# A change to a kernel

A Trainium2 kernel in raw Bass. Each change is traced through the code before it is run; then its result is given, and at the end why.

## The inputs

From the reference program:

~~~python
D_MODEL = 1024
BATCH = 1
SEQ = 256
DEPTH = 2
N_Q_HEADS = 16
N_KV_HEADS = 2
HEAD_DIM = 64
WINDOW = 128
ATT_BLOCK = 128
GLA_HEADS = 4
GLA_DK = 128
GLA_DV = 256
GLA_RANK = 16
GLA_GATE_NORMALIZER = 16.0
GLA_CHUNK = 16
D_FF = 2816
N_MOD = 9
EPS = 1e-6
ATT_Q_W = N_Q_HEADS * HEAD_DIM
ATT_KV_W = N_KV_HEADS * HEAD_DIM
GLA_K_W = GLA_HEADS * GLA_DK
GLA_V_W = GLA_HEADS * GLA_DV
IN_SPLIT_SIZES = (ATT_Q_W, ATT_KV_W, ATT_KV_W, GLA_K_W, GLA_K_W, GLA_V_W, GLA_RANK, GLA_V_W, D_MODEL, D_MODEL)
IN_COLS = ATT_Q_W + 2 * ATT_KV_W + 2 * GLA_K_W + 2 * GLA_V_W + GLA_RANK + 2 * D_MODEL
kernel_name = 'hybrid_swa_gla_macaron_adaln'
_drawn_inputs = setup_inputs
def setup_inputs(seed: int = 0) -> dict:
    key = jax.random.key(seed)
    ks = jax.random.split(key, 20)
    def w(k, shape, fan_in, gain=1.0):
        return jax.random.normal(k, shape, jnp.float32) * (gain * fan_in ** -0.5)
    def norm_gain(k, shape):
        return 1.0 + 0.02 * jax.random.normal(k, shape, jnp.float32)
    L = DEPTH
    return {
        'x': jax.random.normal(ks[0], (BATCH, SEQ, D_MODEL), jnp.float32),
        'c': jax.random.normal(ks[1], (BATCH, D_MODEL), jnp.float32),
        'ada_w': w(ks[2], (L, D_MODEL, N_MOD * D_MODEL), D_MODEL, 0.5),
        'ada_b': 0.02 * jax.random.normal(ks[3], (L, N_MOD * D_MODEL), jnp.float32),
        'norm1': norm_gain(ks[4], (L, D_MODEL)),
        'ffn1_w_in': w(ks[5], (L, D_MODEL, 2 * D_FF), D_MODEL),
        'ffn1_w_out': w(ks[6], (L, D_FF, D_MODEL), D_FF),
        'norm_mix': norm_gain(ks[7], (L, D_MODEL)),
        'mix_w_in': w(ks[8], (L, D_MODEL, IN_COLS), D_MODEL),
        'attn_sinks': jax.random.normal(ks[9], (L, N_Q_HEADS), jnp.float32),
        'gla_w_gate': w(ks[10], (L, GLA_RANK, GLA_K_W), GLA_RANK),
        'gla_b_gate': 0.1 * jax.random.normal(ks[11], (L, GLA_K_W), jnp.float32),
        'gla_out_norm': norm_gain(ks[12], (L, GLA_DV)),
        'mix_w_out': w(ks[13], (L, D_MODEL, D_MODEL), D_MODEL),
        'norm2': norm_gain(ks[14], (L, D_MODEL)),
        'ffn2_w_in': w(ks[15], (L, D_MODEL, 2 * D_FF), D_MODEL),
        'ffn2_w_out': w(ks[16], (L, D_FF, D_MODEL), D_FF),
        'final_norm': norm_gain(ks[17], (D_MODEL,)),
    }
def setup_inputs(seed=0):
    import zlib
    import numpy as np
    out = dict(_drawn_inputs(seed))
    spreads = {}
    factors = {'norm1': 8.0,
     'norm_mix': 8.0,
     'attn_sinks': 64.0,
     'gla_b_gate': 7.801,
     'gla_out_norm': 8.0,
     'norm2': 8.0,
     'final_norm': 8.115}
    for name, (base, spread) in spreads.items():
        noise = np.random.default_rng([zlib.crc32(name.encode()), seed]).standard_normal(out[name].shape)
        drawn = base * np.exp(spread * noise) if base else spread * noise
        out[name] = __import__('jax').numpy.asarray(drawn.astype(out[name].dtype))
    for name, factor in factors.items():
        out[name] = (out[name] * factor).astype(out[name].dtype)
    return out
~~~

## The kernel

This version passes the check below. Parts that the changes do not touch are left out, as marked.

~~~python
from contextlib import ExitStack
import concourse.bass as bass
from concourse import mybir
F32 = mybir.dt.float32
F32R = mybir.dt.float32r
I32 = mybir.dt.int32
ALU = mybir.AluOpType
ACT = mybir.ActivationFunctionType
AX_X = mybir.AxisListType.X
P = 128
L = 2
D = 1024
KD = D // P
SEQ = 256
T = SEQ // P
D_FF = 2816
FC = 256
NJ = D_FF // FC
HEADS, DH, GROUP = 16, 64, 8
GH, DK, DV, RANK = 4, 128, 256, 16
CH = 16
NC = P // CH
EPS = 1e-6
MASKED = -1e30
RSQRT_SEED = float(0x5F3759DF)
UNIT = 2048
KA = 4
QKV0 = RANK + 2 * 128
N_CHUNK = 13
MIX_UNITS = 2 * N_CHUNK + KD // 2
NS = 3
MQ = MIX_UNITS // NS
FFN_UNITS = (NJ, NJ, NJ - 1)
NSEQ = [2 * n + MQ for n in FFN_UNITS]
ADA_W = 3 * D
C_VB0, C_LKV, C_Q, C_VB1, C_KB, C_QB, C_R, C_GB, C_GA = 0, 1, 2, 4, 5, 6, 7, 9, 11
TRANSPOSED = (C_KB, C_QB, C_Q, C_Q + 1)
HEAD_ORDER = [0, 1, 2, 3, 8, 9, 10, 11, 4, 5, 6, 7, 12, 13, 14, 15]
ADA_AT = ((0, 0), (2, 2), (4, 4), (6, 7), (9, 9), (11, 12), (14, 15), (17, 18))
SPLIT_FIRST = (5, 11, 21, 22)
def mix_plan():
    steps = {
        4: [("gate_z",)], 5: [("gate_log",)], 11: [("gate_exp",), ("ks_diff", 0)], 12: [("k_turn",), ("ks_mul", 0)],
        13: [("q_exp",), ("state",)], 18: [("lin_rms", 0)],
        22: [("lin_norm", 0), ("lin_rms", 1), ("lin_norm", 1)],
    }
    for r in range(4):
        for at, what in ((14, "a"), (15, "o")):
# ... lines 49 to 56 left out
    split_lo = {u: [("split_lo", u + NS - 1)] for u in range(22)}
    split_lo[22] = [("split_lo", 24), ("split_lo", 25)]
# ... lines 59 to 83 left out
PLAN = mix_plan()
class Signal:
    def __init__(self, sem, per_layer, before=0, by=1):
        self.sem, self.per_layer, self.before, self.by = sem, per_layer, before, by
    def at(self, layer, n):
        return layer * (self.per_layer * self.by) + (n + self.before) * self.by
class Chain:
    def __init__(self, engine, sem, per_layer):
        self.engine, self.sem, self.per_layer = engine, sem, per_layer
        self.before, self.start, self.n = 0, 0, 0
    def enter(self, layer):
        self.before = self.n
        self.start, self.n = layer * self.per_layer + self.before, 0
    def leave(self):
        assert self.n == self.per_layer, (self.n, self.per_layer)
        self.start, self.n = L * self.per_layer + self.before, 0
    def link(self, ins):
        self.n += 1
        ins.then_inc(self.sem, 1)
        self.engine.wait_ge(self.sem, self.start + self.n)
NEWTON_THREES = (3.0, 12.0, 768.0)
NEWTON_SCALE = 2.0 ** 26
ACT_CHAIN, DVE_CHAIN = 2, 108
def trunk(nc, x_in, cond_in, stream0, stream1, stream2, w_last, ada_first, ada_w, ada_bias, gains, sinks, gate_w, gate_b,
          gla_gain, final_gain, out):
    w_stream = (stream0, stream1, stream2)
    with ExitStack() as ctx:
        def sb(name, shape, dt=F32):
            return ctx.enter_context(nc.sbuf_tensor(name, shape, dt))
        def signal(name, per_layer, before=0, by=1):
            return Signal(ctx.enter_context(nc.semaphore(name)), per_layer, before, by)
        w_raw = [sb(f"w_raw{s}", [P, UNIT]) for s in range(NS)]
        w_hi = [sb(f"w_hi{s}", [P, UNIT], F32R) for s in range(NS)]
        w_lo = [sb(f"w_lo{s}", [P, UNIT], F32R) for s in range(NS)]
# ... lines 118 to 136 left out
        gla_gain_row = sb("gla_gain_row", [P, DV])
        att_mask = sb("att_mask", [P, 3 * P])
        gla_mask = sb("gla_mask", [P, P])
        with ExitStack() as ffn_ctx:
            silu_g = ffn_ctx.enter_context(nc.sbuf_tensor("silu_g", [P, T, FC], F32))
            hidden = ffn_ctx.enter_context(nc.sbuf_tensor("hidden", [P, T, FC], F32))
            hid_hi = ffn_ctx.enter_context(nc.sbuf_tensor("hid_hi", [P, 2, SEQ], F32R))
            hid_lo = ffn_ctx.enter_context(nc.sbuf_tensor("hid_lo", [P, 2, SEQ], F32R))
            last_raw = ffn_ctx.enter_context(nc.sbuf_tensor("last_raw", [P, UNIT], F32))
            last_hi = ffn_ctx.enter_context(nc.sbuf_tensor("last_hi", [P, UNIT], F32R))
            last_lo = ffn_ctx.enter_context(nc.sbuf_tensor("last_lo", [P, UNIT], F32R))
        with ExitStack() as first_ctx:
            ada_stage = [first_ctx.enter_context(nc.sbuf_tensor(f"ada_stage{k}", [P, 2 * D], F32)) for k in range(KD)]
            diag = [first_ctx.enter_context(nc.sbuf_tensor(f"diag{t}", [P, P], F32)) for t in range(T)]
# ... lines 151 to 156 left out
        w_gates = sb("w_gates", [P, T, D])
# ... lines 158 to 176 left out
        ps = ctx.enter_context(nc.psum_tensor("ps", [P, 8, 512], F32))
        SUMS, HID, Y = 3, 2, 4
        SCORES, TURNED, LIN = 4, 5, 6
        HID_PARTS = NJ + 2
        const_in = signal("const_in", 0, by=16)
        stage_in = [signal(f"stage_in{k}", 0, by=16) for k in range(KD)]
        raw_in = [signal(f"raw_in{s}", NSEQ[s], by=16) for s in range(NS)]
        last_in = signal("last_in", 2, by=16)
        ada_in = signal("ada_in", 3 * KD, by=16)
        seeded = [signal(f"seeded{m}", 3, by=16) for m in range(3)]
        layer_in = signal("layer_in", 4, by=16)
        out_sent = signal("out_sent", 0, by=16)
        made = signal("made", 0)
        acc_cleared = signal("acc_cleared", 3)
        keys_cleared = signal("keys_cleared", 0)
        cond_ready = signal("cond_ready", 0)
        hi_done = [signal(f"hi_done{s}", NSEQ[s]) for s in range(NS)]
        half_hi_done = signal("half_hi_done", 2)
        last_hi_done = signal("last_hi_done", 2)
        squared = signal("squared", 3 * T)
        h_mod_act = signal("h_mod_act", 3 * T)
        h_hi_done = signal("h_hi_done", 3 * T * 2)
        silu_done = signal("silu_done", 2 * NJ * T)
        hid_hi_done = signal("hid_hi_done", 2 * HID_PARTS)
        gate_row_done = signal("gate_row_done", 6)
        act_chain = ctx.enter_context(nc.semaphore("act_chain"))
# ... lines 203 to 228 left out
        dve_chain = ctx.enter_context(nc.semaphore("dve_chain"))
# ... lines 230 to 237 left out
        th_used = signal("th_used", 6)
# ... lines 239 to 261 left out
        FFN1, MIX, FFN2 = range(3)
        q0 = {FFN1: [0, 0, 0], MIX: list(FFN_UNITS), FFN2: [n + MQ for n in FFN_UNITS]}
        ffn_no = {FFN1: 0, FFN2: 1}
        MADE = 9
        CONSTS = 4
        def bank_of(c):
            return 2 * (c % 2)
        def flat(ap):
            return ap.rearrange("p a b -> p (a b)")
        def chunk_done(engine, layer, c):
            u = 2 * c + 1
            engine.wait_ge(used[u % NS].sem, used[u % NS].at(layer, q0[MIX][u % NS] + u // NS + 1))
        def hid_no(f, j, t=1):
            if isinstance(j, int) and j == 0:
                return f * HID_PARTS + 1 + t
            if isinstance(j, int) and j == NJ - 1:
                return f * HID_PARTS + NJ + 1 + t
            return f * HID_PARTS + j + 2
        def hid_bank(j, t):
            return ps[:, 1 if (j, t) == (0, 0) else HID, :].rearrange("p (k i) -> p k i", k=2)[:, :, t * P:(t + 1) * P]
        def half_of(buf, t, half):
            return buf[:, half * KA:(half + 1) * KA, t * P:(t + 1) * P]
        def as_tiles(ap):
            return ap.rearrange("p (k i) -> p k i", i=P)
        block = ctx.enter_context(nc.Block())
        @block.sync
        def _(sp):
            sp.dma_start(cond[:, :], cond_in).then_inc(const_in.sem, 16)
            sp.dma_start(gain_cols[:, :, :], gains).then_inc(const_in.sem, 16)
            sp.dma_start(x[:, :, :], x_in).then_inc(const_in.sem, 16)
            sp.wait_ge(first_cleared.sem, 1)
            sp.dma_start(ada_acc[0:1, 1:3, :], ada_bias[0:1, 1:3, :]).then_inc(const_in.sem, 16)
            for k in range(KD):
                sp.dma_start(ada_stage[k][:, :], ada_first[k]).then_inc(stage_in[k].sem, 16)
            def load(s, layer, q):
                sp.wait_ge(lo_done[s].sem, lo_done[s].at(layer, q))
                sp.dma_start(w_raw[s][:, :], w_stream[s][bass.ds(layer * NSEQ[s] + q, 1)].rearrange("a p n -> p (a n)"))\
                    .then_inc(raw_in[s].sem, 16)
            def load_ada(layer, n):
                sp.wait_ge(ada_used.sem, ada_used.at(layer, n))
                sp.dma_start(ada_raw[:, :], ada_w[bass.ds(layer * (3 * KD) + n, 1)].rearrange("a p n -> p (a n)"))\
                    .then_inc(ada_in.sem, 16)
            def ffn(layer, stage):
                q = q0[stage]
                for s in range(NS):
                    load(s, layer, q[s])
                load(0, layer, q[0] + 1)
                load(1, layer, q[1] + 1)
                load_ada(layer, stage * KD)
                with sp.Fori(1, KD) as j:
                    load(0, layer, q[0] + 1 + j)
                    load(1, layer, q[1] + 1 + j)
                    load(2, layer, q[2] + j)
                    load_ada(layer, stage * KD + j)
                sp.dma_start(last_raw[:, :], w_last[bass.ds(layer * 2 + ffn_no[stage], 1)]
                             .rearrange("a p n -> p (a n)")).then_inc(last_in.sem, 16)
                with sp.Fori(KD, NJ - 1) as j:
                    load(0, layer, q[0] + 1 + j)
                    load(1, layer, q[1] + 1 + j)
                    load(2, layer, q[2] + j)
            with sp.Fori(0, L) as layer:
                ffn(layer, FFN1)
                for dst, src in ((sink_rows, sinks), (gate_weight, gate_w), (gate_bias, gate_b), (gla_gain_row, gla_gain)):
                    sp.dma_start(dst[:, :], src[bass.ds(layer, 1)].rearrange("a p n -> p (a n)"))\
                        .then_inc(layer_in.sem, 16)
                for u in range(2 * NS - 1):
                    load(u % NS, layer, q0[MIX][u % NS] + u // NS)
                load_ada(layer, MIX * KD)
                for what, *arg in PLAN:
                    if what == "split_lo" and arg[0] + NS < MIX_UNITS:
                        u = arg[0] + NS
                        load(u % NS, layer, q0[MIX][u % NS] + u // NS)
                    elif what == "ada" and 2 in arg[1] and arg[0] + 1 < KD:
                        load_ada(layer, MIX * KD + arg[0] + 1)
                ffn(layer, FFN2)
            for s in (0, 1):
                load(s, L, 0)
            sp.wait_ge(ada_used.sem, ada_used.at(L, 0))
            sp.dma_start(ada_raw[:, 0:D], final_gain).then_inc(const_in.sem, 16)
            for t in range(T):
                sp.wait_ge(final_done.sem, t + 1)
                sp.dma_start(out[t * P:(t + 1) * P, :], xn[:, t, :]).then_inc(out_sent.sem, 16)
            sp.wait_ge(out_sent.sem, T * 16)
        @block.gpsimd
        def _(pool):
            def seed(n):
                pool.memset(ada_acc[:, :, :], 0.0).then_inc(acc_cleared.sem, 1)
                pool.wait_ge(acc_cleared.sem, n)
                for m in range(3):
                    pool.dma_start(ada_acc[0:1, m, :], ada_bias[n:n + 1, m, :]).then_inc(seeded[m].sem, 16)
            pool.memset(ident[:, :], 0.0).then_inc(made.sem, 1)
            pool.memset(ones[:, :], 1.0).then_inc(made.sem, 1)
            pool.memset(att_mask[:, :], 0.0).then_inc(made.sem, 1)
            pool.memset(gla_mask[:, :], 1.0).then_inc(made.sem, 1)
            pool.wait_ge(made.sem, 4)
            pool.affine_select(out=ident[:, :], in_=ident[:, :], compare_op=ALU.not_equal, fill=1.0, base=0,
                               pattern=[[-1, P]], channel_multiplier=1).then_inc(made.sem, 1)
            pool.affine_select(out=att_mask[:, 0:P], in_=att_mask[:, 0:P], compare_op=ALU.is_gt, fill=MASKED,
                               base=0, pattern=[[1, P]], channel_multiplier=-1).then_inc(made.sem, 1)
            for i in (1, 2):
                pool.affine_select(out=att_mask[:, i * P:(i + 1) * P], in_=att_mask[:, i * P:(i + 1) * P],
                                   compare_op=ALU.is_ge, fill=MASKED, base=0, pattern=[[-1, P]],
                                   channel_multiplier=1).then_inc(made.sem, 1)
            pool.affine_select(out=gla_mask[:, :], in_=gla_mask[:, :], compare_op=ALU.is_ge, fill=0.0, base=0,
                               pattern=[[1, P]], channel_multiplier=-1).then_inc(made.sem, 1)
            pool.wait_ge(stage_used.sem, KD)
            pool.memset(k_scaled[:, :, :, :], 0.0).then_inc(keys_cleared.sem, 1)
            for n in range(3 * L):
                pool.wait_ge(cols_sum.sem, cols_sum.at(0, n))
                seed(n + 1)
        @block.scalar
        def _(act):
            chain = Chain(act, act_chain, ACT_CHAIN)
            def split_hi(s, layer, q):
                act.wait_ge(raw_in[s].sem, raw_in[s].at(layer, q + 1))
                act.wait_ge(used[s].sem, used[s].at(layer, q))
                act.activation(w_hi[s][:, :], w_raw[s][:, :], ACT.Copy).then_inc(hi_done[s].sem, 1)
            def square(layer, n, t):
                act.wait_ge(x_ready.sem, x_ready.at(layer, (n - 1) * T + t + 1))
                act.activation(xn[:, t, :], x[:, t, :], ACT.Square, accum_out=sum_sq[:, t:t + 1])\
                    .then_inc(squared.sem, 1)
            def prepare(layer, n, t):
                act.wait_ge(x_tr.sem, x_tr.at(layer, (n * T + t) * 2 + 2))
                act.wait_ge(mods_ready.sem, mods_ready.at(layer, n))
                for half, mod in enumerate((h_mod_dve, h_mod_act)):
                    for k in range(KA + 2 * half, KA + 2 * half + 2):
                        last = act.activation(xn[:, t, k * P:(k + 1) * P],
                                              ps[:, 2 * t + 1, (k - KA) * P:(k - KA + 1) * P], ACT.Identity,
                                              bias=mod_shift[:, k:k + 1], scale=mod_scale[:, k:k + 1])
                    if half == 1:
                        last.then_inc(h_mod_act.sem, 1)
                    act.wait_ge(mod.sem, mod.at(layer, n * T + t + 1))
                    act.activation(half_of(h_hi, t, half), as_tiles(xn[:, t, half * 512:(half + 1) * 512]), ACT.Copy)\
                        .then_inc(h_hi_done.sem, 1)
            def gate_half(layer, stage, half):
                act.wait_ge(gate_sum.sem, gate_sum.at(layer, 2 * stage + half + 1))
                act.activation(gate_row[:, half * 512:(half + 1) * 512], ps[:, SUMS, :], ACT.Copy,
                               scale=1.0 if stage == MIX else 0.5).then_inc(gate_row_done.sem, 1)
            def ffn(layer, stage):
                q, f = q0[stage], ffn_no[stage]
                def hid_part(j):
                    act.wait_ge(hid_tr.sem, hid_tr.at(layer, hid_no(f, j)))
                    act.wait_ge(used[2].sem, used[2].at(layer, q[2] + j))
                    act.activation(flat(hid_hi[:, :, :]), ps[:, HID, :], ACT.Copy).then_inc(hid_hi_done.sem, 1)
                def hid_tile(j, t):
                    act.wait_ge(hid_tr.sem, hid_tr.at(layer, hid_no(f, j, t)))
                    if j and t == 0:
                        act.wait_ge(down_t0.sem, down_t0.at(layer, f + 1))
                    elif j:
                        act.wait_ge(used[2].sem, used[2].at(layer, q[2] + NJ - 1))
                    act.activation(hid_hi[:, :, t * P:(t + 1) * P], hid_bank(j, t), ACT.Copy)\
                        .then_inc(hid_hi_done.sem, 1)
                def silu(j, t, first=False):
                    if t == 0:
                        act.wait_ge(gu0_done.sem, gu0_done.at(layer, f * NJ + j + 1))
                    else:
                        act.wait_ge(used[1].sem, used[1].at(layer, q[1] + j + 1))
                    if not first:
                        act.wait_ge(hidden_done.sem, hidden_done.at(layer, (f * NJ + j) * T + t + 1 - T))
                    act.activation(silu_g[:, t, :], ps[:, t, 0:FC], ACT.Silu).then_inc(silu_done.sem, 1)
# ... lines 422 to 428 left out
                for half, done in enumerate((half_hi_done, hi_done[0])):
                    cols = slice(half * UNIT // 2, (half + 1) * UNIT // 2)
                    act.activation(w_hi[0][:, cols], w_raw[0][:, cols], ACT.Copy).then_inc(done.sem, 1)
                silu(0, 1, first=True)
                split_hi(1, layer, q[1] + 1)
                def step(j):
                    split_hi(0, layer, q[0] + j + 1)
                    for t in range(T):
                        silu(j, t)
                    split_hi(1, layer, q[1] + j + 1)
                    split_hi(2, layer, q[2] + j)
# ... lines 440 to 444 left out
                act.wait_ge(last_in.sem, last_in.at(layer, f + 1))
                act.activation(last_hi[:, :], last_raw[:, :], ACT.Copy).then_inc(last_hi_done.sem, 1)
                gate_half(layer, stage, 0)
                hid_part(NJ - 2)
                split_hi(0, layer, q[0] + NJ)
                for t in range(T):
                    silu(NJ - 1, t)
                split_hi(1, layer, q[1] + NJ)
                hid_tile(NJ - 1, 0)
                gate_half(layer, stage, 1)
                square(layer, stage + 1, 0)
                hid_tile(NJ - 1, 1)
                if stage == FFN1:
                    split_hi(2, layer, q[2] + NJ - 1)
                prepare(layer, stage + 1, 0)
            def mix(layer):
                square(layer, MIX, 1)
                prepare(layer, MIX, 1)
                for what, *arg in PLAN:
                    if what == "split_hi":
                        u = arg[0]
                        split_hi(u % NS, layer, q0[MIX][u % NS] + u // NS)
                    elif what == "evac":
                        c, b = arg[0], bank_of(arg[0])
                        if c == C_QB:
                            continue
                        chunk_done(act, layer, c)
                        if c == C_LKV:
                            act.activation(lr_t[0:RANK], ps[0:RANK, b, 0:SEQ], ACT.Copy)
                            act.activation(k_t[:, :], ps[:, b, SEQ:2 * SEQ], ACT.Copy)
                            act.activation(flat(v_att[:, :, :]), ps[:, b + 1, 0:SEQ], ACT.Copy).then_inc(evac_act.sem, 1)
                        elif c == C_KB:
                            act.activation(flat(kb_t[:, :, :]), flat(ps[:, b:b + 2, :]), ACT.Copy)\
# ... lines 478 to 482 left out
                        elif c in (C_VB0, C_VB1):
                            o = 0 if c == C_VB0 else 512
                            act.activation(vb[:, :, o:o + 512], ps[:, b:b + 2, :], ACT.Copy).then_inc(evac_act.sem, 1)
                        else:
                            n = c - C_R
                            if n:
                                act.wait_ge(th_used.sem, th_used.at(layer, n))
                            else:
                                act.wait_ge(q_ready.sem, q_ready.at(layer, 1))
# ... lines 492 to 507 left out
                    elif what == "k_turn":
                        act.wait_ge(k_state_tr.sem, k_state_tr.at(layer, 1))
                        act.activation(k_state_t[:, :], ps[:, LIN, :], ACT.Copy).then_inc(k_state_t_done.sem, 1)
                    elif what == "state":
                        act.wait_ge(state_mm.sem, state_mm.at(layer, 1))
                        act.activation(state[:, :], flat(ps[:, LIN:LIN + 2, :]), ACT.Copy).then_inc(state_done.sem, 1)
                    elif what == "ks_diff":
                        act.wait_ge(ks_diff.sem, ks_diff.at(layer, arg[0] + 1))
# ... lines 516 to 531 left out
                    elif what == "head":
# ... lines 533 to 540 left out
                        if 2 <= i:
                            h = HEAD_ORDER[i - 2]
                            act.wait_ge(turned.sem, turned.at(layer, i))
                            act.activation(xn[:, :, h * DH:(h + 1) * DH],
                                           ps[:, TURNED, 3 * P:4 * P].rearrange("p (t d) -> p t d", t=T),
                                           ACT.Copy).then_inc(att_out.sem, 1)
                        if 1 <= i <= HEADS:
                            act.wait_ge(turned.sem, turned.at(layer, i))
# ... lines 549 to 575 left out
                chain.enter(layer)
                ffn(layer, FFN1)
                mix(layer)
                ffn(layer, FFN2)
            chain.leave()
            square(L, 0, 1)
        @block.vector
        def _(dve):
            chain = Chain(dve, dve_chain, DVE_CHAIN)
            def split_lo(s, layer, q):
                dve.wait_ge(hi_done[s].sem, hi_done[s].at(layer, q + 1))
                dve.tensor_tensor(w_lo[s][:, :], w_raw[s][:, :], w_hi[s][:, :].bitcast(F32), ALU.subtract)\
                    .then_inc(lo_done[s].sem, 1)
            def rsqrt(y, v, tmp, sums, width):
                chain.link(dve.tensor_scalar(v, sums, 1.0 / width, EPS, ALU.mult, ALU.add))
                chain.link(dve.tensor_scalar(y.bitcast(I32), v.bitcast(I32), -0.5, RSQRT_SEED, ALU.mult, ALU.add))
                for n in range(3):
                    chain.link(dve.scalar_tensor_tensor(out=tmp, in0=y, scalar=-0.5, in1=y, op0=ALU.mult, op1=ALU.mult))
                    chain.link(dve.tensor_tensor(tmp, tmp, v, ALU.mult))
                    last = dve.scalar_tensor_tensor(out=y, in0=tmp, scalar=1.5, in1=y, op0=ALU.add, op1=ALU.mult)
                    if n < 2:
                        chain.link(last)
                return last
            def norm(layer, n, t):
                v, y = newton[:, 0, t:t + 1], rstd[:, t:t + 1]
                r = newton[:, 1, t:t + 1]
                dve.wait_ge(squared.sem, squared.at(layer, n * T + t + 1))
                chain.link(dve.tensor_scalar(v, sum_sq[:, t:t + 1], NEWTON_SCALE / D, NEWTON_SCALE * EPS,
                                             ALU.mult, ALU.add))
                chain.link(dve.tensor_scalar(y.bitcast(I32), v.bitcast(I32), -0.5, RSQRT_SEED - 2.0 ** 31,
                                             ALU.mult, ALU.add))
                for three in NEWTON_THREES:
                    chain.link(dve.scalar_tensor_tensor(out=r, in0=y, scalar=y, in1=v, op0=ALU.mult, op1=ALU.mult))
                    chain.link(dve.scalar_tensor_tensor(out=y, in0=r, scalar=three, in1=y, op0=ALU.subtract,
                                                        op1=ALU.mult))
            def norm_diag(layer, n, t):
                norm(layer, n, t)
                dve.tensor_scalar(diag[t][:, :], ident[:, :], rstd[:, t:t + 1], None, ALU.mult)\
                    .then_inc(diag_done.sem, 1)
            def prepare(layer, n, t):
                dve.wait_ge(mods_ready.sem, mods_ready.at(layer, n))
                dve.wait_ge(x_tr.sem, x_tr.at(layer, (n * T + t) * 2 + 1))
                for k in range(KA):
                    last = dve.tensor_scalar(xn[:, t, k * P:(k + 1) * P], ps[:, 2 * t, k * P:(k + 1) * P],
                                             mod_scale[:, k:k + 1], mod_shift[:, k:k + 1], ALU.mult, ALU.add)
                last.then_inc(h_mod_dve.sem, 1)
                for half in range(2):
                    dve.wait_ge(h_hi_done.sem, h_hi_done.at(layer, (n * T + t) * 2 + half + 1))
                    dve.tensor_tensor(half_of(h_lo, t, half), as_tiles(xn[:, t, half * 512:(half + 1) * 512]),
                                      half_of(h_hi, t, half).bitcast(F32), ALU.subtract).then_inc(h_ready.sem, 1)
            def residual(layer, stage, t):
                if t == 0:
                    dve.wait_ge(gate_row_done.sem, gate_row_done.at(layer, 2 * stage + 2))
                    dve.wait_ge(y0_done.sem, y0_done.at(layer, stage + 1))
                elif stage == MIX:
                    dve.wait_ge(used[2].sem, used[2].at(layer, q0[MIX][2] + MQ))
                else:
                    dve.wait_ge(last_used.sem, last_used.at(layer, ffn_no[stage] + 1))
                chain.link(dve.tensor_tensor(xn[:, t, :], flat(ps[:, Y + 2 * t:Y + 2 * t + 2, :]), gate_row[:, :],
                                             ALU.mult))
                dve.tensor_tensor(x[:, t, :], x[:, t, :], xn[:, t, :], ALU.add).then_inc(x_ready.sem, 1)
            def next_stage(layer, stage):
                take_mods(layer, stage, layer * 3 + (stage + 1))
                prepare(layer, stage + 1, 0)
                residual(layer, stage, 1)
            def add_ada(layer, stage, k, vectors=(0, 1, 2)):
                n = stage * KD + k
                dve.wait_ge(ada_in.sem, ada_in.at(layer, n + 1))
                dve.wait_ge(ada_used.sem, ada_used.at(layer, n))
                col = cond[:, k:k + 1] if isinstance(k, int) else cond[:, bass.ds(k, 1)]
                for m in vectors:
                    last = dve.scalar_tensor_tensor(out=ada_acc[:, m, :], in0=ada_raw[:, m * D:(m + 1) * D], scalar=col,
                                                    in1=ada_acc[:, m, :], op0=ALU.mult, op1=ALU.add)
                if 2 in vectors:
                    last.then_inc(ada_used.sem, 1)
            def take_mods(layer, stage, n_gain):
                dve.wait_ge(cols_sum.sem, cols_sum.at(layer, stage + 1))
                dve.tensor_copy(mod_shift[:, :], ps[:, SUMS, 0:KD])
                gain = gain_cols[:, n_gain:n_gain + 1, :] if isinstance(n_gain, int) else gain_cols[:, bass.ds(n_gain, 1), :]
                dve.scalar_tensor_tensor(out=mod_scale[:, :], in0=ps[:, SUMS, KD:2 * KD], scalar=1.0,
                                         in1=flat(gain), op0=ALU.add, op1=ALU.mult).then_inc(mods_ready.sem, 1)
            def ffn(layer, stage):
                q, f = q0[stage], ffn_no[stage]
                def hid_part(j):
                    dve.wait_ge(hid_hi_done.sem, hid_hi_done.at(layer, hid_no(f, j)))
                    dve.tensor_tensor(flat(hid_lo[:, :, :]), ps[:, HID, :], flat(hid_hi[:, :, :]).bitcast(F32),
                                      ALU.subtract).then_inc(hid_ready.sem, 1)
                def hid_tile(j, t):
                    dve.wait_ge(hid_hi_done.sem, hid_hi_done.at(layer, hid_no(f, j, t)))
                    rows = (slice(None), slice(None), slice(t * P, (t + 1) * P))
                    dve.tensor_tensor(hid_lo[rows], hid_bank(j, t), hid_hi[rows].bitcast(F32), ALU.subtract)\
                        .then_inc(hid_ready.sem, 1)
                def gated(j, t):
                    dve.wait_ge(silu_done.sem, silu_done.at(layer, (f * NJ + j) * T + t + 1))
                    dve.tensor_tensor(hidden[:, t, :], silu_g[:, t, :], ps[:, t, FC:2 * FC], ALU.mult)\
                        .then_inc(hidden_done.sem, 1)
                def step(j):
                    split_lo(0, layer, q[0] + j + 1)
                    for t in range(T):
                        gated(j, t)
                    split_lo(1, layer, q[1] + j + 1)
                    split_lo(2, layer, q[2] + j)
# ... lines 678 to 684 left out
                for half in range(2):
                    if half == 0:
                        dve.wait_ge(half_hi_done.sem, half_hi_done.at(layer, f + 1))
                    else:
                        dve.wait_ge(hi_done[0].sem, hi_done[0].at(layer, q[0] + 2))
                    cols = slice(half * UNIT // 2, (half + 1) * UNIT // 2)
                    last = dve.tensor_tensor(w_lo[0][:, cols], w_raw[0][:, cols], w_hi[0][:, cols].bitcast(F32),
# ... lines 692 to 719 left out
            def mix(layer):
                norm_diag(layer, MIX, 1)
                prepare(layer, MIX, 1)
                for m in range(3):
                    dve.wait_ge(seeded[m].sem, seeded[m].at(layer, MIX + 1))
                dve.wait_ge(layer_in.sem, layer_in.at(layer, 4))
                chain.link(dve.tensor_scalar(gla_gain_row[:, :], gla_gain_row[:, :], 0.25, None, ALU.mult))
                for what, *arg in PLAN:
                    if what == "split_lo":
                        u = arg[0]
                        split_lo(u % NS, layer, q0[MIX][u % NS] + u // NS)
                    elif what == "ada":
                        add_ada(layer, MIX, *arg)
                    elif what == "evac":
                        c, b = arg[0], bank_of(arg[0])
                        if c == C_QB:
                            chunk_done(dve, layer, c)
                            dve.tensor_scalar(flat(qb_t[:, :, :]), flat(ps[:, b:b + 2, :]), DK ** -0.5, None, ALU.mult)\
                                .then_inc(evac_dve.sem, 1)
                        if c < C_R:
                            continue
                        n, o = c - C_R, 512 * ((c - C_R) % 2)
                        cols = (slice(None), slice(None), slice(o, o + 512))
                        dve.wait_ge(tanh_done.sem, tanh_done.at(layer, n + 1))
                        if c < C_GB:
                            dve.scalar_tensor_tensor(out=w_gates[cols], in0=th_buf, scalar=1.0, in1=ps[:, b:b + 2, :],
                                                     op0=ALU.add, op1=ALU.mult).then_inc(th_used.sem, 1)
                        elif c < C_GA:
                            dve.scalar_tensor_tensor(out=w_gates[cols], in0=th_buf, scalar=1.0, in1=w_gates[cols],
                                                     op0=ALU.add, op1=ALU.mult).then_inc(th_used.sem, 1)
                            dve.wait_ge(th_used.sem, th_used.at(layer, n + 1))
                            for t in range(T):
                                part = w_gates[:, t, o:o + 512].rearrange("p (h v) -> p h v", v=DV)
                                last = dve.tensor_tensor(part, part, gla_gain_row[:, :].rearrange("p (a v) -> p a v", a=1)
                                                         .broadcast_to([P, 512 // DV, DV]), ALU.mult)
                            chain.link(last)
                        else:
                            dve.scalar_tensor_tensor(out=xn[cols], in0=th_buf, scalar=1.0, in1=xn[cols],
                                                     op0=ALU.add, op1=ALU.mult).then_inc(th_used.sem, 1)
                            dve.wait_ge(th_used.sem, th_used.at(layer, n + 1))
                            dve.tensor_tensor(xn[cols], xn[cols], vb[cols], ALU.add).then_inc(merged.sem, 1)
                    elif what == "gate_z":
                        dve.wait_ge(z_mm.sem, z_mm.at(layer, 1))
                        for h in range(GH):
                            last = dve.tensor_scalar(z_buf[:, h, :], ps[:, LIN + h // 2, (h % 2) * SEQ:(h % 2 + 1) * SEQ],
                                                     gate_bias[:, h:h + 1], None, ALU.add)
                        last.then_inc(z_done.sem, 1)
                    elif what == "gate_log":
# ... lines 768 to 776 left out
                        dve.tensor_tensor(k_state[:, :, :], g_cum[:, :, P - 1:P].broadcast_to([P, GH, P]),
                                          g_cum[:, :, 0:P], ALU.subtract).then_inc(diffs_done.sem, 1)
                        by_chunk = flat(g_cum[:, :, :]).rearrange("p (c i) -> p c i", i=CH)
                        dve.tensor_tensor(flat(z_buf[:, :, :]).rearrange("p (c i) -> p c i", i=CH), by_chunk,
                                          by_chunk[:, :, 0:1].broadcast_to([P, GH * SEQ // CH, CH]),
                                          ALU.subtract).then_inc(diffs_done.sem, 1)
                    elif what == "gate_exp":
                        dve.wait_ge(exps_done.sem, exps_done.at(layer, 1))
# ... lines 785 to 824 left out
                                          gla_mask[:, :].rearrange("p (a i) -> p a i", a=1).broadcast_to([P, 2, P]),
                                          ALU.mult).then_inc(a_ready.sem, 1)
                    elif what == "lin_rms":
                        t = arg[0]
                        heads = slice(t * GH, (t + 1) * GH)
                        dve.wait_ge(lin_squared.sem, lin_squared.at(layer, 2 * t + 2))
                        chain.link(rsqrt(gla_rstd[:, heads], gla_nt[:, 0, heads], gla_nt[:, 1, heads], gla_ss[:, heads], DV))
                    elif what == "lin_norm":
                        t = arg[0]
                        for h in range(GH):
                            o, w = (b[:, t, h * DV:(h + 1) * DV] for b in (vb, w_gates))
                            last = dve.scalar_tensor_tensor(out=o, in0=o, scalar=gla_rstd[:, t * GH + h:t * GH + h + 1],
                                                            in1=w, op0=ALU.mult, op1=ALU.mult)
                        chain.link(last)
                    elif what == "head" and arg[0] < HEADS:
                        i = arg[0]
                        p, h = probs[i % 2], HEAD_ORDER[i]
                        dve.wait_ge(scores_mm.sem, scores_mm.at(layer, i + 1))
                        if i >= 2:
# ... lines 844 to 852 left out
                    elif what == "att_norm":
# ... lines 854 to 857 left out
                        dve.wait_ge(soft_ready.sem, soft_ready.at(layer, done))
                        dve.tensor_tensor(part, neg_max[:, heads, :], sinks_twice, ALU.add).then_inc(sink_diff.sem, 1)
                        dve.wait_ge(sink_exp_done.sem, sink_exp_done.at(layer, arg[0] + 1))
                        chain.link(dve.tensor_tensor(part, row_sum[:, heads, :], part, ALU.add))
# ... lines 862 to 917 left out
        def _(pe):
            def product(o, lhs, rhs, start, stop, shared=False):
                for n, (a, b) in enumerate(((0, 0), (1, 0), (0, 1))):
                    last = pe.matmul(o, lhs[a], rhs[b], start=start and n == 0, stop=stop and n == 2,
                                     skip_group_check=shared)
                return last
            def unit_ready(s, layer, q):
                pe.wait_ge(lo_done[s].sem, lo_done[s].at(layer, q + 1))
            def prepare(layer, n, t):
                pe.wait_ge(diag_done.sem, diag_done.at(layer, n * T + t + 1))
                for half in range(2):
                    for k in range(KA):
                        o = (half * KA + k) * P
                        last = pe.matmul(ps[:, 2 * t + half, k * P:(k + 1) * P], x[:, t, o:o + P], diag[t][:, :],
                                         start=True, stop=True)
                    last.then_inc(x_tr.sem, 1)
            def h_is_ready(layer, n, t, half):
                pe.wait_ge(h_ready.sem, h_ready.at(layer, (n * T + t) * 2 + half + 1))
            def h_tile(k, t):
                return [part[:, k, t * P:(t + 1) * P] for part in (h_hi, h_lo)]
            def w_cols(s, a, b):
                return [part[s][:, a:b] for part in (w_hi, w_lo)]
            def down(t, parts, w, k0, start, stop, sums=False):
                for k in range(2):
                    for n in range(2):
                        if sums:
                            sum_cols(2 * k + n)
                        o = (2 * k + n) * 512
                        last = product(ps[:, Y + 2 * t + n, :], [a[:, k0 + k, t * P:(t + 1) * P] for a in parts],
                                       [part[:, o:o + 512] for part in w], start=start and k == 0, stop=stop and k == 1)
                return last
            def sum_gate(layer, stage, half):
                if half:
                    pe.wait_ge(gate_row_done.sem, gate_row_done.at(layer, 2 * stage + 1))
                else:
                    pe.wait_ge(ada_used.sem, ada_used.at(layer, (stage + 1) * KD))
                pe.matmul(ps[:, SUMS, :], ones[:, :], ada_acc[:, 0, half * 512:(half + 1) * 512], start=True, stop=True)\
                    .then_inc(gate_sum.sem, 1)
            def sum_cols(quarter):
                for i in range(quarter * KD // 2, (quarter + 1) * KD // 2):
                    m, k = 1 + i // KD, i % KD
                    last = pe.matmul(ps[:, SUMS, i:i + 1], ada_acc[:, m, k * P:(k + 1) * P], ones[:, 0:1],
                                     start=True, stop=True)
                if quarter == 3:
                    last.then_inc(cols_sum.sem, 1)
            def ffn(layer, stage):
                q, f = q0[stage], ffn_no[stage]
                def up(j, half, t):
                    for k in range(KA):
                        last = product(ps[:, t, :], h_tile(half * KA + k, t), w_cols(half, k * 512, (k + 1) * 512),
                                       start=half == 0 and k == 0, stop=half == 1 and k == KA - 1)
                    if t == 1:
                        last.then_inc(used[half].sem, 1)
                    elif half == 1:
                        last.then_inc(gu0_done.sem, 1)
                def up0(j):
                    unit_ready(0, layer, q[0] + j)
                    for t in range(T):
                        pe.wait_ge(hidden_done.sem, hidden_done.at(layer, (f * NJ + j) * T + t + 1 - T))
                        up(j, 0, t)
                def up1(j):
                    unit_ready(1, layer, q[1] + j)
                    for t in range(T):
                        up(j, 1, t)
                def turn(j, t, bank=HID):
                    pe.wait_ge(hidden_done.sem, hidden_done.at(layer, (f * NJ + j) * T + t + 1))
                    for k in range(2):
                        last = pe.transpose(ps[:, bank, k * SEQ + t * P:k * SEQ + (t + 1) * P],
                                            hidden[:, t, k * P:(k + 1) * P], ident[:, :])
                    return last
                def turns(j):
                    turn(j, 0)
                    turn(j, 1).then_inc(hid_tr.sem, 1)
                def hid_is_ready(j, t=1):
                    pe.wait_ge(hid_ready.sem, hid_ready.at(layer, hid_no(f, j, t)))
                def downs(j):
                    hid_is_ready(j)
                    unit_ready(2, layer, q[2] + j)
                    for t in range(T):
                        last = down(t, (hid_hi, hid_lo), (w_hi[2], w_lo[2]), 0, False, False)
                    last.then_inc(used[2].sem, 1)
# ... lines 999 to 1013 left out
                hid_is_ready(0, 1)
                down(1, (hid_hi, hid_lo), (w_hi[2], w_lo[2]), 0, True, False).then_inc(used[2].sem, 1)
                with pe.Fori(2, NJ - 1) as j:
                    up0(j)
# ... lines 1018 to 1038 left out
            def evacuated(layer, c):
                if c == C_QB:
                    pe.wait_ge(evac_dve.sem, evac_dve.at(layer, 1))
                elif c < C_R:
                    pe.wait_ge(evac_act.sem, evac_act.at(layer, c + 1))
                elif c < C_GB:
                    pe.wait_ge(th_used.sem, th_used.at(layer, c - C_R + 1))
                else:
                    pe.wait_ge(tanh_done.sem, tanh_done.at(layer, c - C_R + 1))
            def turn_merged(layer, half):
                pe.wait_ge(merged.sem, merged.at(layer, half + 1))
                for t in range(T):
                    for k in range(KA):
                        last = pe.transpose(ps[:, 2 - 2 * half + t, k * P:(k + 1) * P],
                                            xn[:, t, half * 512 + k * P:half * 512 + (k + 1) * P], ident[:, :])
                last.then_inc(mrg_tr.sem, 1)
# ... lines 1055 to 1179 left out
                def out_unit(n, tiles):
                    u = 2 * N_CHUNK + n
                    unit_ready(u % NS, layer, q0[MIX][u % NS] + u // NS)
                    for t in tiles:
                        last = down(t, (h_hi, h_lo), (w_hi[u % NS], w_lo[u % NS]), 2 * n, n == 0, n == KD // 2 - 1)
                        if t == 1:
                            last.then_inc(used[u % NS].sem, 1)
                    return last
# ... lines 1188 to 1213 left out
def kernel(**inputs):
# ... lines 1215 to 1218 left out
    def tiles(w):
        return w.reshape(w.shape[0] // P, P, w.shape[1]).transpose(1, 0, 2)
    stream = [np.zeros((L * n + 1, P, UNIT), np.float32) for n in NSEQ]
    last = np.empty((L * 2, P, UNIT), np.float32)
    sizes = (HEADS * DH, 2 * DH, 2 * DH, GH * DK, GH * DK, GH * DV, RANK, GH * DV, D, D)
    at = [0]
# ... lines 1225 to 1230 left out
    for layer in range(L):
# ... lines 1232 to 1269 left out
    def cols(v):
        return v.reshape(-1, P).T
# ... lines 1272 to 1291 left out
    args = [nc.dram_tensor(k, v.shape, mybir.dt.from_np(v.dtype), kind="ExternalInput").ap() for k, v in arrays.items()]
    out = nc.dram_tensor("out", (SEQ, D), F32, kind="ExternalOutput").ap()
# ... lines 1294 to 1297 left out
~~~

## The check

Each version is built for the chip and then run in the instruction-level simulator with its race detector on. The run must end, and the outputs must be finite and agree with the reference within bounds. A version can fail by a data race, a semaphore race, a deadlock, NaN or inf, wrong values, a read of memory that it has not written, or a refusal by the build. The simulator fills memory that was never written with NaN and refuses most reads of bytes that still belong to an earlier tile.

## Change 1, to the kernel above

~~~diff
--- before.py
+++ after.py
@@ -35,6 +35,8 @@
 ADA_W = 3 * D
 C_VB0, C_LKV, C_Q, C_VB1, C_KB, C_QB, C_R, C_GB, C_GA = 0, 1, 2, 4, 5, 6, 7, 9, 11
 TRANSPOSED = (C_KB, C_QB, C_Q, C_Q + 1)
+def mix_width(u):
+    return KA * QKV0 if u // 2 == C_LKV else UNIT
 HEAD_ORDER = [0, 1, 2, 3, 8, 9, 10, 11, 4, 5, 6, 7, 12, 13, 14, 15]
 ADA_AT = ((0, 0), (2, 2), (4, 4), (6, 7), (9, 9), (11, 12), (14, 15), (17, 18))
 SPLIT_FIRST = (5, 11, 21, 22)
@@ -103,7 +105,7 @@
         self.engine.wait_ge(self.sem, self.start + self.n)
 NEWTON_THREES = (3.0, 12.0, 768.0)
 NEWTON_SCALE = 2.0 ** 26
-ACT_CHAIN, DVE_CHAIN = 2, 108
+ACT_CHAIN, DVE_CHAIN = 2, 106
 def trunk(nc, x_in, cond_in, stream0, stream1, stream2, w_last, ada_first, ada_w, ada_bias, gains, sinks, gate_w, gate_b,
           gla_gain, final_gain, out):
     w_stream = (stream0, stream1, stream2)
@@ -189,6 +191,7 @@
         made = signal("made", 0)
         acc_cleared = signal("acc_cleared", 3)
         keys_cleared = signal("keys_cleared", 0)
+        gain_done = signal("gain_done", 2)
         cond_ready = signal("cond_ready", 0)
         hi_done = [signal(f"hi_done{s}", NSEQ[s]) for s in range(NS)]
         half_hi_done = signal("half_hi_done", 2)
@@ -293,9 +296,10 @@
             sp.dma_start(ada_acc[0:1, 1:3, :], ada_bias[0:1, 1:3, :]).then_inc(const_in.sem, 16)
             for k in range(KD):
                 sp.dma_start(ada_stage[k][:, :], ada_first[k]).then_inc(stage_in[k].sem, 16)
-            def load(s, layer, q):
+            def load(s, layer, q, width=UNIT):
                 sp.wait_ge(lo_done[s].sem, lo_done[s].at(layer, q))
-                sp.dma_start(w_raw[s][:, :], w_stream[s][bass.ds(layer * NSEQ[s] + q, 1)].rearrange("a p n -> p (a n)"))\
+                sp.dma_start(w_raw[s][:, 0:width],
+                             w_stream[s][bass.ds(layer * NSEQ[s] + q, 1)].rearrange("a p n -> p (a n)")[:, 0:width])\
                     .then_inc(raw_in[s].sem, 16)
             def load_ada(layer, n):
                 sp.wait_ge(ada_used.sem, ada_used.at(layer, n))
@@ -325,7 +329,7 @@
                     sp.dma_start(dst[:, :], src[bass.ds(layer, 1)].rearrange("a p n -> p (a n)"))\
                         .then_inc(layer_in.sem, 16)
                 for u in range(2 * NS - 1):
-                    load(u % NS, layer, q0[MIX][u % NS] + u // NS)
+                    load(u % NS, layer, q0[MIX][u % NS] + u // NS, mix_width(u))
                 load_ada(layer, MIX * KD)
                 for what, *arg in PLAN:
                     if what == "split_lo" and arg[0] + NS < MIX_UNITS:
@@ -367,15 +371,24 @@
             pool.wait_ge(stage_used.sem, KD)
             pool.memset(k_scaled[:, :, :, :], 0.0).then_inc(keys_cleared.sem, 1)
             for n in range(3 * L):
+                if (n - 1) % 3 == MIX:
+                    layer = n // 3
+                    for half in range(2):
+                        pool.wait_ge(th_used.sem, th_used.at(layer, C_GB + half - C_R + 1))
+                        for t in range(T):
+                            part = w_gates[:, t, half * 512:(half + 1) * 512].rearrange("p (h v) -> p h v", v=DV)
+                            last = pool.tensor_tensor(part, part, gla_gain_row[:, :].rearrange("p (a v) -> p a v", a=1)
+                                                      .broadcast_to([P, 512 // DV, DV]), ALU.mult)
+                        last.then_inc(gain_done.sem, 1)
                 pool.wait_ge(cols_sum.sem, cols_sum.at(0, n))
                 seed(n + 1)
         @block.scalar
         def _(act):
             chain = Chain(act, act_chain, ACT_CHAIN)
-            def split_hi(s, layer, q):
+            def split_hi(s, layer, q, width=UNIT):
                 act.wait_ge(raw_in[s].sem, raw_in[s].at(layer, q + 1))
                 act.wait_ge(used[s].sem, used[s].at(layer, q))
-                act.activation(w_hi[s][:, :], w_raw[s][:, :], ACT.Copy).then_inc(hi_done[s].sem, 1)
+                act.activation(w_hi[s][:, 0:width], w_raw[s][:, 0:width], ACT.Copy).then_inc(hi_done[s].sem, 1)
             def square(layer, n, t):
                 act.wait_ge(x_ready.sem, x_ready.at(layer, (n - 1) * T + t + 1))
                 act.activation(xn[:, t, :], x[:, t, :], ACT.Square, accum_out=sum_sq[:, t:t + 1])\
@@ -455,7 +468,7 @@
                 square(layer, stage + 1, 0)
                 hid_tile(NJ - 1, 1)
                 if stage == FFN1:
-                    split_hi(2, layer, q[2] + NJ - 1)
+                    split_hi(2, layer, q[2] + NJ - 1, mix_width(2))
                 prepare(layer, stage + 1, 0)
             def mix(layer):
                 square(layer, MIX, 1)
@@ -463,7 +476,7 @@
                 for what, *arg in PLAN:
                     if what == "split_hi":
                         u = arg[0]
-                        split_hi(u % NS, layer, q0[MIX][u % NS] + u // NS)
+                        split_hi(u % NS, layer, q0[MIX][u % NS] + u // NS, mix_width(u))
                     elif what == "evac":
                         c, b = arg[0], bank_of(arg[0])
                         if c == C_QB:
@@ -582,9 +595,10 @@
         @block.vector
         def _(dve):
             chain = Chain(dve, dve_chain, DVE_CHAIN)
-            def split_lo(s, layer, q):
+            def split_lo(s, layer, q, width=UNIT):
                 dve.wait_ge(hi_done[s].sem, hi_done[s].at(layer, q + 1))
-                dve.tensor_tensor(w_lo[s][:, :], w_raw[s][:, :], w_hi[s][:, :].bitcast(F32), ALU.subtract)\
+                dve.tensor_tensor(w_lo[s][:, 0:width], w_raw[s][:, 0:width], w_hi[s][:, 0:width].bitcast(F32),
+                                  ALU.subtract)\
                     .then_inc(lo_done[s].sem, 1)
             def rsqrt(y, v, tmp, sums, width):
                 chain.link(dve.tensor_scalar(v, sums, 1.0 / width, EPS, ALU.mult, ALU.add))
@@ -727,7 +741,7 @@
                 for what, *arg in PLAN:
                     if what == "split_lo":
                         u = arg[0]
-                        split_lo(u % NS, layer, q0[MIX][u % NS] + u // NS)
+                        split_lo(u % NS, layer, q0[MIX][u % NS] + u // NS, mix_width(u))
                     elif what == "ada":
                         add_ada(layer, MIX, *arg)
                     elif what == "evac":
@@ -747,12 +761,6 @@
                         elif c < C_GA:
                             dve.scalar_tensor_tensor(out=w_gates[cols], in0=th_buf, scalar=1.0, in1=w_gates[cols],
                                                      op0=ALU.add, op1=ALU.mult).then_inc(th_used.sem, 1)
-                            dve.wait_ge(th_used.sem, th_used.at(layer, n + 1))
-                            for t in range(T):
-                                part = w_gates[:, t, o:o + 512].rearrange("p (h v) -> p h v", v=DV)
-                                last = dve.tensor_tensor(part, part, gla_gain_row[:, :].rearrange("p (a v) -> p a v", a=1)
-                                                         .broadcast_to([P, 512 // DV, DV]), ALU.mult)
-                            chain.link(last)
                         else:
                             dve.scalar_tensor_tensor(out=xn[cols], in0=th_buf, scalar=1.0, in1=xn[cols],
                                                      op0=ALU.add, op1=ALU.mult).then_inc(th_used.sem, 1)
@@ -831,6 +839,7 @@
                         chain.link(rsqrt(gla_rstd[:, heads], gla_nt[:, 0, heads], gla_nt[:, 1, heads], gla_ss[:, heads], DV))
                     elif what == "lin_norm":
                         t = arg[0]
+                        dve.wait_ge(gain_done.sem, gain_done.at(layer, 2))
                         for h in range(GH):
                             o, w = (b[:, t, h * DV:(h + 1) * DV] for b in (vb, w_gates))
                             last = dve.scalar_tensor_tensor(out=o, in0=o, scalar=gla_rstd[:, t * GH + h:t * GH + h + 1],
~~~

### Trace

1. The diff, hunk by hunk.
 - `mix_width(u)` gives `KA * QKV0` for units with `u // 2 == C_LKV`, otherwise `UNIT`.
 - `DVE_CHAIN` goes from 108 to 106.
 - New semaphore `gain_done`, 2 per layer, before 0.
 - `load` takes a width, touching `w_raw[s]`, the DRAM slice and `raw_in[s]`.
 - The first five mix loads pass `mix_width(u)`.
 - Pool: before its `cols_sum` wait it multiplies `w_gates` by `gla_gain_row`, waits on `th_used`, and increments `gain_done`.
 - `split_hi` takes a width; the FFN1 tail and the PLAN branch pass it.
 - `split_lo` takes a width; the PLAN branch passes it.
 - DVE loses one wait on `th_used`, two multiplies and one chain link in each GB chunk.
 - `lin_norm` gains a wait on `gain_done.at(layer, 2)`.

2. Which units shrink? QKV0 = 16 + 256 = 272 and KA = 4, so the width is 1088. `u // 2 == 1` gives u = 2 (slot 2) and u = 3 (slot 0). Loads: `range(2 * NS - 1)` covers 0 to 4, so both pass the width. The PLAN load uses `arg[0] + NS`; the printed dictionary starts `split_lo` at `u + NS - 1` = 2, so those loads begin at 5. None needs the short width.

3. Does every stage of units 2 and 3 agree? Unit 2's hi split is the FFN1 tail: `q[2] + NJ - 1` = 10, and `q0[MIX][2]` = 10. It passes `mix_width(2)` = 1088. Its lo split is the PLAN entry at key 0, with width. Unit 3's lo split is the entry at key 1. The printed ffn tail splits hi only for units 0, 1 and 2 (slots 0, 1, 2), so unit 3 comes through the PLAN branch, which passes the width. The plan lines that place it are left out, but every PLAN `split_hi` goes through that branch. Hi, lo and raw use the same range.

4. Do the untouched columns 1088 to 2047 open a race? The next unit in slot 2 is u = 5. Its load still waits `lo_done[2].at(layer, q)`, a count that includes all earlier lo splits, and its `split_hi` waits `used[2].at(layer, q)`, covering all earlier PE readers. The older full-width accesses are before those counts. The counts per unit are unchanged, one increment each. Ordered.

5. Does PE read past column 1088 for chunk 1? The unit body and the host packing are left out. The printed evacuation of C_LKV takes `ps[0:RANK, b, 0:SEQ]`, a 128-row k part and v in `ps[:, b + 1, 0:SEQ]`, two 128-column tiles. So each k tile needs 16 + 128 + 128 = 272 weight columns, exactly QKV0, and four make 1088. A packed stride of QKV0 fits and a stride of 512 would not. The stride itself is not printed; nothing printed contradicts 272. The old streams start as zeros, which allows short units. This remains the unseen part.

6. Pool loop by hand. MIX = 1. n = 0: -1 % 3 = 2, no. n = 1: 0, no. n = 2: 1, yes, layer 0. n = 3: 2, no; n = 4: 0, no. n = 5: 4 % 3 = 1, yes, layer 1. C_GB - C_R = 2, so the waits are `th_used.at(layer, 3)` and `.at(layer, 4)`: 3 and 4, then 9 and 10. DVE increments `th_used` once per chunk for n = 0 to 5, six per layer. The third and fourth are the GB chunks, and the increment sits on the write of `w_gates[cols]`. Columns match: n = 2 has o = 0, n = 3 has o = 512.

7. Can the new waits block Pool before a needed seed? `mix` needs `seeded[m].at(layer, 2)`, issued by `seed(2)` in iteration n = 1, before the gain block of n = 2. `seed(3)` comes after the gain, following `cols_sum.at(0, 2)`; it feeds FFN2. `th_used` 3 and 4 depend on chunks 9 and 10 of the mix, which need no later seed. In layer 1, `seed(5)` is issued at n = 4, before the block at n = 5. No cycle through the seeds.

8. Can DVE wait on `gain_done` before issuing the increments Pool needs? `lin_norm` reads all of `w_gates[:, t, ...]`, and sits at plan step 22. In the earlier version DVE itself had to form both GB halves before this read, or the values were wrong. So in DVE order chunks 9 and 10 come before `lin_norm`, and `th_used` reaches 4 with no need of `gain_done`. The needed value is `gain_done.at(layer, 2)` = 2 and then 4, exactly two increments per layer.

9. Does the increment on `last` cover the t = 0 multiply? Only the t = 1 instruction carries it. The Trainium skill's TensorE page gives strict FIFO for each Q7 core, and its GPSIMD page gives completion when all eight cores' writes have drained. Each core finishes its share of t = 0 first, so the increment implies both. The warning about consecutive Pool instructions concerns partitions another core wrote; here the two write disjoint columns and each element stays in its own partition.

10. `gla_gain_row`: DVE scales it by 0.25 under `chain.link` at mix start, before any `th_used` increment of the layer, so Pool reads the scaled row. The reload in layer 1 comes after sync waits on `lo_done` of later splits; DVE issued those after its `gain_done` wait in layer 0. The Pool read is therefore ordered before the DMA.

11. `w_gates` is allocated after `ffn_ctx` and `first_ctx` close, so it may share bytes with `silu_g`, `hidden` or the stages. FFN2 begins after merged results, which follow `lin_norm`, which waits for Pool. Pool's first touch follows DVE's own writes through `th_used`. The alias adds no unordered pair.

12. The removed DVE wait and link. After GB n = 2, the next gate chunk waits `tanh_done`, and the printed ACT waits `th_used.at(layer, n)` before making the next tanh. GA writes `xn`, not `w_gates`, and retains its own wait. `lin_norm` gets `w_gates` through DVE to Pool to DVE. Its `gla_rstd` inputs come through `lin_rms` links. Two links leave per layer (GB n = 2, 3), and 108 - 2 = 106, so `leave` agrees and all `start` values stay consistent. Left-out DVE branches could have leaned on the removed waits, but none is printed doing so.

13. Operand legality: the Pool multiply uses three fp32 SBUF operands, no PSUM, shape [128, 2, 256], with the zero-step broadcast on an input. Its value is the same product as before. All names used (`w_gates`, `gla_gain_row`, `th_used`) exist in the enclosing scope before the blocks run. No buffer is added.

14. Weighing: no printed line fails. The riskiest new access is Pool's in-place multiply of `w_gates`; `pool.wait_ge(th_used.sem, ...)` opens it and `dve.wait_ge(gain_done.sem, gain_done.at(layer, 2))` closes it. The remaining doubt is the unseen packing of chunk 1, where a wider stride would give wrong values. The forecast is a pass.

Verdict before the run: it passes the check (chance of passing: 87 in 100).

### Result

The version passed the check.

## Why change 1 passed

A near version deadlocked:

~~~text
DeadlockException: Deadlock detected!
simulate(): machine quiescent with 45 timeline(s) still parked — deadlock:
  core 0 I-2136: parked on SemWait { wait: SyncWait { sync_type: semaphore, id: 114, ant_name: Some("seeded0"), wait_mode: sem_ge_reg, wait_value: None, wait_reg: Some("DVE_tmp_2132") }, receive_overhead_ns: 11 }
  core 0 I-3879: parked on SemWait { wait: SyncWait { sync_type: semaphore, id: 152, ant_name: Some("lo_done2"), wait_mode: sem_ge_reg, wait_value: None, wait_reg: Some("PE_tmp_3876") }, receive_overhead_ns: 29 }
~~~

From that version to this one:

~~~diff
--- before.py
+++ after.py
@@ -372,5 +372,5 @@
             pool.memset(k_scaled[:, :, :, :], 0.0).then_inc(keys_cleared.sem, 1)
             for n in range(3 * L):
-                if n % 3 == MIX:
+                if (n - 1) % 3 == MIX:
                     layer = n // 3
                     for half in range(2):
~~~

The edit moves the gain multiply of `w_gates` into Pool's seeding loop, so Pool can now stop on `th_used` before it issues a seed. It breaks most easily if the seed held back is one that the mix itself needs.

`if (n - 1) % 3 == MIX:` fires at n = 2 and n = 5. By then `seed(2)` and `seed(5)` have been issued in iterations 1 and 4. DVE enters `mix` with `seeded[m].at(layer, MIX + 1)`, which is 32 in layer 0 and 80 in layer 1, exactly those seeds.

The near version's `if n % 3 == MIX:` fires at n = 1, before `seed(2)`. Pool would then wait for `th_used` 3. Only DVE raises it, inside the PLAN loop that follows the `seeded` waits. The message shows DVE parked on `seeded0` and PE on `lo_done2`, whose next increment comes from a DVE split. Pool's own park is not among the printed lines, but in the printed code only Pool's `seed` raises `seeded0`, and the one line that differs puts the `th_used` wait before `seed(2)`.

The results are protected by `gain_done`: two increments per layer, and `dve.wait_ge(gain_done.sem, gain_done.at(layer, 2))` before `lin_norm` reads the gates. The rule is in the code: a queue must not wait for work that needs its own later instruction.

On a chip. No chip run of this version is shown, and a pass in the simulator leaves that open.

The trace in hindsight. The forecast was right. Steps 6 and 7 decided it: the gain blocks fall at n = 2 and n = 5, after `seed(2)` and `seed(5)`, and step 7 names exactly the seed the near version withholds. Recounted: `th_used` 3 and 4, then 9 and 10; width 4 × 272 = 1088; chain 108 - 2 = 106; `gain_done` 2, then 4. Step 5 rested on left-out packing and PE lines, and the pass settles that chunk 1 fits in 1088 columns. Step 8 inferred from the earlier version that chunks 9 and 10 come before `lin_norm` in DVE order; the pass agrees. Step 12's doubt about unseen DVE branches that relied on the removed waits is settled for the simulator.

To carry over. When work is moved onto an engine whose in-order loop also issues seeds for a later stage, list for each new wait what its producer must first receive, and check with the real loop indices that the loop has already issued it.
